# A change to a kernel

A Trainium2 kernel in Tile for eight cores. Each change is traced through the code before it is run; then its result is given, and at the end why.

## The inputs

From the reference program:

~~~python
D_MODEL = 1024
BATCH = 1
SEQ = 512
DEPTH = 1
CHUNK = 64
Q_BLOCK = 64
ROPE_THETA = 500000.0
EPS = 1e-6
A_HEADS = 8
A_HEAD_DIM = 64
A_WIDTH = A_HEADS * A_HEAD_DIM
IDX_HEADS = 16
IDX_DIM = 64
TOPK_MAX = 256
B_HEADS = 4
B_HEAD_DIM = 128
B_WIDTH = B_HEADS * B_HEAD_DIM
CONV_WIDTH = 4
IN_SIZES = (
    A_WIDTH, A_WIDTH, A_WIDTH, A_WIDTH,
    IDX_HEADS * IDX_DIM, IDX_DIM, IDX_HEADS,
    B_WIDTH, B_WIDTH, B_WIDTH, B_WIDTH, B_WIDTH,
    B_HEADS, B_HEADS,
    D_MODEL, D_MODEL,
)
N_IN = sum(IN_SIZES)
kernel_name = 'hybrid_dsa_mlstm_gated_merge'
_drawn_inputs = setup_float32
def setup_float32(seed: int = 0) -> dict:
    key = jax.random.key(0)
    ks = jax.random.split(key, 12)
    f32 = jnp.float32
    x = jax.random.normal(ks[0], (BATCH, SEQ, D_MODEL), f32)
    norm_g = 1.0 + 0.05 * jax.random.normal(ks[1], (DEPTH, D_MODEL), f32)
    w_in = jax.random.normal(ks[2], (DEPTH, D_MODEL, N_IN), f32) * D_MODEL ** -0.5
    conv_w = jax.random.normal(ks[3], (DEPTH, CONV_WIDTH, 2 * B_WIDTH), f32) * CONV_WIDTH ** -0.5
    conv_b = 0.02 * jax.random.normal(ks[4], (DEPTH, 2 * B_WIDTH), f32)
    b_igate = 0.1 * jax.random.normal(ks[5], (DEPTH, B_HEADS), f32)
    b_fgate = 3.0 + 3.0 * jax.random.uniform(ks[6], (DEPTH, B_HEADS), f32)
    head_norm_g = 1.0 + 0.05 * jax.random.normal(ks[7], (DEPTH, B_WIDTH), f32)
    w_branch_a = jax.random.normal(ks[8], (DEPTH, A_WIDTH, D_MODEL), f32) * A_WIDTH ** -0.5
    w_branch_b = jax.random.normal(ks[9], (DEPTH, B_WIDTH, D_MODEL), f32) * B_WIDTH ** -0.5
    w_out = jax.random.normal(ks[10], (DEPTH, D_MODEL, D_MODEL), f32) * D_MODEL ** -0.5
    final_norm_g = 1.0 + 0.05 * jax.random.normal(ks[11], (D_MODEL,), f32)
    return {'x': x, 'norm_g': norm_g, 'w_in': w_in, 'conv_w': conv_w, 'conv_b': conv_b,
            'b_igate': b_igate, 'b_fgate': b_fgate, 'head_norm_g': head_norm_g,
            'w_branch_a': w_branch_a, 'w_branch_b': w_branch_b, 'w_out': w_out,
            'final_norm_g': final_norm_g}
def setup_float32(seed=0):
    import zlib
    import numpy as np
    out = dict(_drawn_inputs(seed))
    spreads = {}
    factors = {'conv_b': 8.0, 'b_igate': 8.0, 'head_norm_g': 3.752}
    for name, (base, spread) in spreads.items():
        noise = np.random.default_rng([zlib.crc32(name.encode()), seed]).standard_normal(out[name].shape)
        drawn = base * np.exp(spread * noise) if base else spread * noise
        out[name] = __import__('jax').numpy.asarray(drawn.astype(out[name].dtype))
    for name, factor in factors.items():
        out[name] = (out[name] * factor).astype(out[name].dtype)
    return out
def setup_inputs():
    return {k: jnp.asarray(v).astype(jnp.bfloat16) for k, v in setup_float32(0).items()}
~~~

## The kernel

This version passes the check below. Parts that the changes do not touch are left out, as marked.

~~~python
import numpy as np
import ml_dtypes
import concourse.bass as bass
import concourse.tile as tile
from concourse import mybir
BF = mybir.dt.bfloat16
F32 = mybir.dt.float32
ACT = mybir.ActivationFunctionType
OP = mybir.AluOpType
AX = mybir.AxisListType
GROUPS = [list(range(8))]
BIG = 1e30
NIT = 9
SPAN_LO, SPAN = 2.65, 4.4
O_AQ, O_AK, O_AV, O_AZ = 0, 512, 1024, 1536
O_IQ, O_IK, O_IW = 2048, 3072, 3136
O_BQ, O_BK, O_BV, O_BZ, O_BO = 3152, 3664, 4176, 4688, 5200
O_BI, O_GA, O_GB = 5712, 5720, 6744
NCF = 8 + 3 * NIT
def input_shard_spec():
    return {}
def _consts():
# ... lines 23 to 30 left out
    rot = np.zeros((128, 128), np.float32)
# ... lines 32 to 46 left out
    cf = np.zeros((8, 128, NCF), np.float32)
    s = np.arange(512)
    for S in range(8):
        adm[S] = np.where(s < 64 * (S + 1), 0.0, -BIG)
        t = 64 * S + np.arange(64)
        for st in range(4):
# ... lines 53 to 57 left out
        st = SPAN * 3.0 ** -(np.arange(NIT) + 1.0)
# ... lines 59 to 72 left out
def kernel(tc, ins, outs):
# ... lines 74 to 77 left out
    pid = nc.partition_id()
    with tc.sbuf_pool(name="per", bufs=1) as per, tc.sbuf_pool(name="wk", bufs=2) as wk, \
            tc.psum_pool(name="ps", bufs=8) as psp, tc.manual_schedule():
        def pp(shape, dt=F32):
            return psp.tile(shape, dt, name="pp", tag="pp", bufs=4)
        def pq(shape, dt=F32):
            return psp.tile(shape, dt, name="pq", tag="pq", bufs=3)
        def p1(shape, dt=F32):
            return psp.tile(shape, dt, name="p1", tag="p1", bufs=1)
        def T(shape, dt, name, tag=None):
            return per.tile(shape, dt, name=name, tag=tag or name)
        V, S, G, PE = nc.vector, nc.scalar, nc.gpsimd, nc.tensor
        def dep(inst, on):
            if on is not None:
                tc.add_manual_dep(inst.ins, on.ins.name,
                                  mybir.DependencyInfo(mybir.DependencyClass.Sync, mybir.DependencyReason.DATA), reason="after exchange")
            return inst
        def load(dst, src, eng=None, on=None):
            return dep((eng or nc.sync).dma_start(out=dst, in_=src), on)
        wv = w_in[0].rearrange("(k p) c -> p k c", p=128)
        def wload(dst, off, n, own=True, on=None):
            load(dst, wv[:, :, bass.ds(pid * n + off, n)] if own else wv[:, :, off:off + n], on=on)
        identt = T([128, 128], BF, "identt")
        S.dma_start(out=identt[:], in_=cst["ident"][:, :])
        grow = T([8, 128], BF, "grow")
        S.dma_start(out=grow[:], in_=ins["norm_g"][0, :].rearrange("(k p) -> k p", p=128))
# ... lines 104 to 106 left out
        rot, emat, trib = mats[:, 0:128], mats[:, 128:256], mats[:, 256:384]
# ... lines 108 to 121 left out
        AFT = T([128, 4, 3, 32], F32, "AFT")
# ... lines 123 to 125 left out
        bda = T([128, 4, 2, 64], BF, "bda")
        G.memset(bda[:], 0.0)
        xt = [T([128, 1024], BF, f"xt{k}") for k in range(4)]
        for k in range(4):
            load(xt[k][:], x[0, k * 128:(k + 1) * 128, :])
        w_iq = T([128, 8, 128], BF, "w_iq")
        wload(w_iq[:], O_IQ, 128)
        load(mats[:], cst["mats"][:, :])
        w_ik = T([128, 8, 2, 64], BF, "w_ik")
        wload(w_ik[:, :, 0, :], O_IK, 64, own=False)
        cs = T([128, 2, 512], BF, "cs")
        load(cs[:], cst["cs"][:, :, :])
        w_iw = T([128, 8, 16], BF, "w_iw")
        wload(w_iw[:], O_IW, 16, own=False)
        w_bif = T([128, 8, 8], BF, "w_bif")
        wload(w_bif[:], O_BI, 8, own=False)
        cf = T([128, NCF], F32, "cf")
        load(cf[:], cst["cf"][bass.ds(pid * 128, 128), :])
        load(gbias[:, 0:4], ins["b_igate"][0, :].unsqueeze(0).broadcast_to([128, 4]))
        load(gbias[:, 4:8], ins["b_fgate"][0, :].unsqueeze(0).broadcast_to([128, 4]))
        w_bqk = T([128, 8, 128], BF, "w_bqk")
        wload(w_bqk[:], O_BQ, 128)
        load(rowsm[0:4, :], ins["conv_w"][0][:, bass.ds(pid * 128, 128)])
        load(rowsm[4:5, :], ins["conv_b"][:, bass.ds(pid * 128, 128)])
        load(rowsm[5:6, 64:128], ins["head_norm_g"][:, bass.ds(pid * 64, 64)])
        ones_f = T([128, 128], F32, "ones_f")
        V.memset(ones_f[:], 1.0)
        ones_b = T([128, 128], BF, "ones_b")
# ... lines 154 to 159 left out
        LN = T([96, 128], F32, "LN")
# ... lines 161 to 167 left out
        gf = T([128, 8], F32, "gf")
        pg = pq([128, 8], BF)
        PE.transpose(pg[:], grow[:], ident[0:8, 0:8])
        V.tensor_copy(out=gf[:], in_=pg[:])
        xg = T([128, 8, 512], BF, "xg")
        ss = T([128, 4], F32, "ss")
        sqj = T([128, 1024], BF, "sqj")
        for k in range(4):
            S.activation(sqj[:], xt[k][:], ACT.Square, accum_out=ss[:, k:k + 1])
        pts = [[pp([128, 4, 256], BF) for _ in range(2)] for _ in range(2)]
        for hf in range(2):
            for t2 in range(2):
                for kt in ((4, 5, 6, 7, 0, 1, 2, 3) if hf and t2 else range(8)):
                    PE.transpose(pts[hf][kt // 4][:, kt % 4, t2 * 128:(t2 + 1) * 128], xt[2 * hf + t2][:, kt * 128:(kt + 1) * 128], ident)
            for kt in range(8):
                d_, s_ = xg[:, kt, hf * 256:hf * 256 + 256], pts[hf][kt // 4][:, kt % 4, :]
                if hf == 0 or kt < 4:
                    V.tensor_scalar(out=d_, in0=s_, scalar1=gf[:, kt:kt + 1], scalar2=None, op0=OP.mult)
                else:
                    S.activation(d_, s_, ACT.Copy, scale=gf[:, kt:kt + 1])
        def proj(p, w, src, c0=0, n=512, ks=range(8)):
            for kt in ks:
                PE.matmul(p, w(kt), src[:, kt, c0:c0 + n], start=kt == 0, stop=kt == 7)
        def flat(w):
            return lambda kt: w[:, kt].rearrange("p a d -> p (a d)")
        qi = T([128, 512], BF, "qi")
        wq_ = lambda kt: w_iq[:, kt, :]
        piq = [pq([128, 256]) for _ in range(2)]
        prr = [pp([128, 256]) for _ in range(2)]
        raw = [T([128, 256], BF, f"raw{h}") for h in range(2)]
        rt = [[T([128, 256], BF, f"rt{h}{a}") for a in range(2)] for h in range(2)]
        dg = T([128, 4, 128], BF, "dg")
        S.activation(ss[:], ss[:], ACT.Ln, scale=1.0 / 1024, bias=epsb[:, 0:1])
        S.activation(ss[:], ss[:], ACT.Exp, scale=-0.5)
        for k in range(4):
            V.tensor_scalar(out=dg[:, k], in0=ident, scalar1=ss[:, k:k + 1], scalar2=None, op0=OP.mult)
        proj(piq[0][:], wq_, xg, 0, 256)
        S.copy(raw[0][:], piq[0][:])
        kperm = (4, 5, 0, 6, 1, 7, 2, 3)
        for i, kt in enumerate(kperm):
            PE.matmul(piq[1][:], wq_(kt), xg[:, kt, 256:512], start=i == 0, stop=i == 7)
        PE.matmul(prr[0][:], rot, raw[0][:], start=True, stop=True)
        S.copy(raw[1][:], piq[1][:])
        G.tensor_copy(out=w_ik[:, :, 1, :], in_=w_ik[:, :, 0, :])
# ... lines 212 to 223 left out
        G.tensor_copy(out=identf[:], in_=ident)
        G.tensor_copy(out=trif[:], in_=trib)
# ... lines 226 to 230 left out
        with tc.collective(replica_groups=GROUPS, shared_outs=[bdq[:]], sems=1, stream="i") as cc:
            (s0,) = cc.sems
            n = 0
            for h in range(2):
                n += cc.remote_dma_broadcast_einops(bdq[64 * h:64 * h + 64, :, h, :], qi[64 * h:64 * h + 64, :], remote_sem=s0,
                                                    rearrange="R p (S t) -> S p R t")
            cc.wait_inc(s0, n, acquire=[bdq[:]])
            e1 = cc.last_trigger
        rbc = T([128, 512], BF, "rbc")
        S.copy(rbc[:], prb[:])
        rawk = T([128, 512], BF, "rawk")
        S.copy(rawk[:], pik[:])
        piw = pq([128, 8, 2])
        for kt in range(8):
            PE.matmul(piw[:].rearrange("p a b -> p (a b)"), xo2[:, kt].rearrange("p a t -> p (a t)"), w_iw[:, kt, :], start=kt == 0, stop=kt == 7)
        prk = pp([128, 512])
        PE.matmul(prk[:], rot, rawk[:], start=True, stop=True)
        pg8 = pq([128, 4, 8])
        for st in range(4):
            for kt in range(8):
                PE.matmul(pg8[:, st, :], xg[:, kt, st * 128:(st + 1) * 128], w_bif[:, kt, :], start=kt == 0, stop=kt == 7)
        psm = p1([128, 8], BF)
        PE.transpose(psm[:], rowsm[:], ident[0:8, 0:8])
        pbqk = pq([128, 512])
        wbq_ = lambda kt: w_bqk[:, kt, :]
        proj(pbqk[:], wbq_, xg, ks=range(4))
        csr = T([128, 2, 512], BF, "csr")
        V.tensor_tensor(out=csr[:], in0=cs[:], in1=rbc[:].unsqueeze(1).broadcast_to([128, 2, 512]), op=OP.mult)
        ki = T([128, 512], BF, "ki")
        rk = [T([128, 512], BF, f"rk{a}") for a in range(2)]
        wsel = T([128, 8], F32, "wsel")
        wtmp = T([128, 8], F32, "wtmp")
        V.tensor_tensor(out=rk[0][:], in0=rawk[:], in1=csr[:, 0, :], op=OP.mult)
        V.tensor_tensor(out=rk[1][:], in0=prk[:], in1=csr[:, 1, :], op=OP.mult)
        V.tensor_tensor(out=ki[:], in0=rk[0][:], in1=rk[1][:], op=OP.add)
        V.tensor_scalar(out=wtmp[:], in0=piw[:, :, 1], scalar1=cf[:, 1:2], scalar2=None, op0=OP.mult)
        V.scalar_tensor_tensor(out=wsel[:], in0=piw[:, :, 0], scalar=cf[:, 0:1], in1=wtmp[:], op0=OP.mult, op1=OP.add)
        gT = T([128, 4, 8], F32, "gT")
        V.tensor_tensor(out=gT[:], in0=pg8[:], in1=ss[:].unsqueeze(2).broadcast_to([128, 4, 8]), op=OP.mult)
        wd = T([128, 8, 128], BF, "wd")
        V.tensor_scalar(out=wd[:, 0, :], in0=emat, scalar1=wsel[:, 0:1], scalar2=None, op0=OP.mult)
        V.tensor_tensor(out=gT[:], in0=gT[:], in1=gbias[:].unsqueeze(1).broadcast_to([128, 4, 8]), op=OP.add)
        for a in range(1, 8):
            if a % 2:
                S.activation(wd[:, a, :], emat, ACT.Copy, scale=wsel[:, a:a + 1])
            else:
                V.tensor_scalar(out=wd[:, a, :], in0=emat, scalar1=wsel[:, a:a + 1], scalar2=None, op0=OP.mult)
        smf = T([128, 8], F32, "smf")
        cbh = T([128, 2], F32, "cbh")
        V.tensor_copy(out=smf[:], in_=psm[:])
        V.tensor_scalar(out=cbh[:], in0=smf[:, 4:6], scalar1=0.5, scalar2=None, op0=OP.mult)
        fa = T([128, 4, 4], F32, "fa")
        S.activation(fa[:], gT[:, :, 4:8], ACT.Abs)
        S.activation(fa[:], fa[:], ACT.Exp, scale=-1.0)
        S.activation(fa[:], fa[:], ACT.Ln, bias=1.0)
        lfT = T([128, 4, 4], F32, "lfT")
        hT = T([128, 8, 512], BF, "hT")
        cdg = T([128, 4, 128], BF, "cdg")
        def hmul(kt, eng=None):
            (eng or V).tensor_tensor(out=hT[:, kt, :], in0=xg[:, kt, :], in1=rbc[:], op=OP.mult)
        for kt in range(3):
            hmul(kt, G)
        for tap in range(4):
            G.tensor_scalar(out=cdg[:, tap], in0=ident, scalar1=smf[:, tap:tap + 1], scalar2=None, op0=OP.mult)
        w_qk = T([128, 8, 128], BF, "w_qk")
        wload(w_qk[:], O_AQ, 128, on=e1)
        admb = T([128, 512], BF, "admb")
        load(admb[:], cst["adm"][bass.ds(pid, 1), :].broadcast_to([128, 512]))
        R = T([96, 256], F32, "R")
        load(R[:], cst["sel"][:, :])
        cm = T([128, 256], BF, "cm")
        load(cm[:], cst["cm"][bass.ds(pid * 128, 128), :])
        w_v = T([128, 8, 2, 64], BF, "w_v")
        wload(w_v[:, :, 0, :], O_AV, 64)
        wload(w_v[:, :, 1, :], O_BV, 64)
        w_bo = T([128, 8, 64], BF, "w_bo")
        wload(w_bo[:], O_BO, 64)
        w_z = T([128, 8, 2, 64], BF, "w_z")
        wload(w_z[:, :, 0, :], O_AZ, 64)
        wload(w_z[:, :, 1, :], O_BZ, 64)
        w_ga = T([128, 8, 128], BF, "w_ga")
        wload(w_ga[:], O_GA, 128)
        w_gb = T([128, 8, 128], BF, "w_gb")
        wload(w_gb[:], O_GB, 128)
        wa = T([128, 4, 1024], BF, "wa")
        load(wa[:], ins["w_branch_a"][0].rearrange("(k p) c -> p k c", p=128))
        wb = T([128, 4, 1024], BF, "wb")
        load(wb[:], ins["w_branch_b"][0].rearrange("(k p) c -> p k c", p=128))
        wo = T([128, 8, 1024], BF, "wo")
        wov = ins["w_out"][0].rearrange("(k p) c -> p k c", p=128)
        xr = T([128, 512], BF, "xr")
        fng = T([128, 512], BF, "fng")
        for nh in range(2):
            load(xr[64 * nh:64 * nh + 64, :], x[0, bass.ds(pid * 64, 64), nh * 512:nh * 512 + 512])
            load(fng[64 * nh:64 * nh + 64, :], ins["final_norm_g"][nh * 512:nh * 512 + 512].unsqueeze(0).broadcast_to([64, 512]))
        load(wo[:, 0:4, :], wov[:, 0:4, :])
        prs, rls = {}, {}
        def sc_front(r):
            prs[r] = pp([128, 512])
            PE.matmul(prs[r][:], bdq[:, r].rearrange("p h t -> p (h t)"), ki[:], start=True, stop=True)
            rls[r] = wk.tile([128, 512], BF, name="rl", bufs=4)
            if r in (1, 2, 4, 5, 7):
                S.activation(rls[r][:], prs[r][:], ACT.Relu)
            else:
                V.tensor_scalar(out=rls[r][:], in0=prs[r][:], scalar1=0.0, scalar2=None, op0=OP.max)
        def sc_back(r):
            PE.matmul(psc[:], wd[:, r, :], rls[r][:], start=r == 0, stop=r == 7)
        for kt in (3, 4):
            hmul(kt, G)
        rawq = T([128, 512], BF, "rawq")
        rq = [T([128, 512], BF, f"rq{a}") for a in range(2)]
        AFs = T([96, 512], F32, "AFs")
        M = T([96, 512], F32, "M")
        psc = pq([128, 512])
        sc_front(0)
        V.scalar_tensor_tensor(out=lfT[:], in0=gT[:, :, 4:8], scalar=0.0, in1=fa[:], op0=OP.min, op1=OP.subtract)
        sc_front(1)
        sc_front(2)
        V.tensor_copy(out=pre[:, 1], in_=lfT[:, 0])
        V.tensor_tensor(out=pre[:, 2], in0=lfT[:, 0], in1=lfT[:, 1], op=OP.add)
        V.tensor_tensor(out=pre[:, 3], in0=pre[:, 2], in1=lfT[:, 2], op=OP.add)
        sc_back(0)
        sc_front(3)
# ... lines 354 to 363 left out
        for r in (5, 6, 7):
            sc_back(r)
        S.preload_act_table_set("exp_and_others")
        pF = p1([128, 4, 4])
        PE.matmul(pF[:], trif[:], lfT[:], start=True, stop=False)
        PE.matmul(pF[:], ones_f[:], pre[:], start=False, stop=True)
        proj(pbqk[:], wbq_, xg, ks=range(4, 8))
        st6 = T([128, 6], F32, "st6")
        V.bn_stats(out=st6[:], in_=psc[:])
        mv = T([128, 2], F32, "mv")
        V.bn_aggr(out=mv[:], in_=st6[:])
        sd = T([128, 1], F32, "sd")
        G.tensor_tensor(out=sd[:], in0=mv[:, 1:2], in1=half[:], op=OP.pow)
        scm = T([128, 512], F32, "scm")
        V.tensor_tensor(out=scm[:], in0=psc[:], in1=admb[:], op=OP.add)
        V.tensor_copy(out=AFT[:, :, 2, 0:4], in_=pF[:])
        V.tensor_tensor(out=AFT[:, :, 0:2, 0:4], in0=gT[:, :, 0:4].unsqueeze(2).broadcast_to([128, 4, 2, 4]),
                        in1=AFT[:, :, 2:3, 0:4].broadcast_to([128, 4, 2, 4]), op=OP.subtract)
        hmul(5, G)
        pexp = T([128, 4, 4, 64], F32, "pexp")
        qk = T([128, 512], BF, "qk")
        vv = T([128, 2, 4, 64], BF, "vv")
        qka_all = T([128, 8, 512], BF, "qka_all")
        va_all = T([128, 8, 4, 64], BF, "va_all")
        qkb = T([128, 512], BF, "qkb")
        pcb = T([128, 512], F32, "pcb")
        th = T([128, 512], F32, "th")
        qkb_all = T([128, 8, 512], BF, "qkb_all")
        vb_all = T([128, 8, 4, 64], BF, "vb_all")
        zz = T([128, 512], BF, "zz")
        bo = T([64, 512], BF, "bo")
        ga = T([128, 512], BF, "ga")
        gb = T([128, 512], BF, "gb")
        thz = T([128, 512], F32, "thz")
        azd = T([128, 8, 64], BF, "azd")
        bzd = T([128, 8, 64], BF, "bzd")
        bod = T([128, 8, 64], BF, "bod")
        ga_all = T([128, 8, 64], BF, "ga_all")
        gb_all = T([128, 8, 64], BF, "gb_all")
        X = {}
        def bexp(b):
            pd = pp([128, 2, 256])
            for i in range(2):
                st = 2 * b + i
                PE.matmul(pd[:, i, :], AFs[0:64, st * 128:(st + 1) * 128], R[0:64, :], start=True, stop=False)
                PE.matmul(pd[:, i, :], ident, cm[:, st * 64:st * 64 + 64].unsqueeze(1).broadcast_to([128, 4, 64]), start=False, stop=True)
            X["pd", b] = pd
        def bexp2(b):
            S.activation(pexp[:, 2 * b:2 * b + 2].rearrange("p s j t -> p (s j t)"), X["pd", b][:].rearrange("p s c -> p (s c)"), ACT.Exp, bias=lnsc[:])
        pAF = p1([96, 512])
        for st in range(4):
            PE.matmul(pAF[:, st * 128:(st + 1) * 128], AFT[:, st].rearrange("p a b -> p (a b)"), identf[:], start=True, stop=True)
        pqk = pq([128, 512])
        wqk_ = lambda kt: w_qk[:, kt, :]
        proj(pqk[:], wqk_, xg, ks=range(4))
        pc = pq([128, 512])
        pv = pq([128, 4, 2, 64])
        sp = T([128, 4, 4, 64], BF, "sp")
        psss = []
        pls = []
        def a0():
            S.copy(AFs[:], pAF[:])
            for tap in range(4):
                PE.matmul(pc[:], cdg[:, tap], u[:, tap:tap + 512], start=tap == 0, stop=tap == 3)
            proj(pqk[:], wqk_, xg, ks=range(4, 8))
            for st in range(4):
                for kt in range(8):
                    PE.matmul(pv[:, st].rearrange("p a d -> p (a d)"), xg[:, kt, st * 128:(st + 1) * 128], w_v[:, kt].rearrange("p a d -> p (a d)"), start=kt == 0, stop=kt == 7)
            X["pbo"] = pp([64, 512])
            proj(X["pbo"][:], lambda kt: w_bo[:, kt, :], hT)
        def v0():
            V.tensor_tensor(out=u[:, 3:515], in0=pbqk[:], in1=rbc[:], op=OP.mult)
        def a1():
            S.activation(pcb[:], pc[:], ACT.Identity, bias=smf[:, 4:5])
        def v1():
            V.tensor_tensor_scan(out=M[32:36, :], data0=AFs[32:36, :], data1=AFs[32:36, :], initial=0.0, op0=OP.max, op1=OP.max)
            for b, src in ((32, M), (64, AFs)):
                G.tensor_tensor(out=R[b:b + 4, :].rearrange("p (j t) -> p j t", j=4), in0=R[b:b + 4, :].rearrange("p (j t) -> p j t", j=4),
                                in1=src[b:b + 4, bass.ds(pid * 64, 64)].unsqueeze(1).broadcast_to([4, 4, 64]), op=OP.mult)
            G.memset(AFs[32:36, :], -1.0)
        def a2():
            S.activation(th[:], pcb[:], ACT.Tanh, scale=0.5)
        def v3():
            V.scalar_tensor_tensor(out=qkb[:], in0=th[:], scalar=1.0, in1=pcb[:], op0=OP.add, op1=OP.mult)
            with tc.collective(replica_groups=GROUPS, shared_outs=[qkb_all[:]], sems=1, stream="i") as cc:
                (s0,) = cc.sems
                n = cc.remote_dma_broadcast_einops(qkb_all[:], qkb[:], remote_sem=s0, repeat="R p t -> S p R t")
                cc.wait_inc(s0, n, acquire=[qkb_all[:]])
        def a3():
            S.activation(rawq[:], pqk[:], ACT.Copy, scale=cf[:, NCF - 1:NCF])
            X["prq"] = pp([128, 512])
            PE.matmul(X["prq"][:], rot, rawq[:], start=True, stop=True)
            G.tensor_tensor(out=rq[0][:], in0=rawq[:], in1=csr[:, 0, :], op=OP.mult)
            bexp(0)
            bexp(1)
            X["pz"] = p1([128, 512])
            proj(X["pz"][:], flat(w_z), hT)
            for b in range(2):
                pss = pq([128, 2, 4, 64])
                for i in range(2):
                    st = 2 * b + i
                    for j in range(4):
                        PE.matmul(pss[:, i, j, :], qkb_all[:, 4 + j, st * 128:st * 128 + 128], qkb_all[:, j, bass.ds(pid * 64, 64)], start=True, stop=True)
                psss.append(pss)
        def v4():
            V.tensor_tensor(out=rq[1][:], in0=X["prq"][:], in1=csr[:, 1, :], op=OP.mult)
        def a4():
            S.activation(bo[:], X["pbo"][:], ACT.Tanh, scale=0.5)
        def v5():
            V.tensor_tensor(out=qk[:], in0=rq[0][:], in1=rq[1][:], op=OP.add)
            with tc.collective(replica_groups=GROUPS, shared_outs=[qka_all[:]], sems=1, stream="i") as cc:
                (s0,) = cc.sems
                n = cc.remote_dma_broadcast_einops(qka_all[:], qk[:], remote_sem=s0, repeat="R p t -> S p R t")
                cc.wait_inc(s0, n, acquire=[qka_all[:]])
        def a5():
            bexp2(0)
        def v6():
            V.tensor_tensor(out=vv[:].rearrange("p a s d -> p s a d"), in0=pv[:],
                            in1=ss[:].unsqueeze(2).unsqueeze(3).broadcast_to([128, 4, 2, 64]), op=OP.mult)
            with tc.collective(replica_groups=GROUPS, shared_outs=[va_all[:], vb_all[:], bod[:]], sems=1, stream="i") as cc:
                (s0,) = cc.sems
                n = 0
                for h in range(2):
                    n += cc.remote_dma_broadcast_einops(bod[64 * h:64 * h + 64], bo[:], remote_sem=s0, rearrange="R p (S t) -> S p R t")
                n += cc.remote_dma_broadcast_einops(vb_all[:], vv[:, 1], remote_sem=s0, repeat="R p a t -> S p R a t")
                n += cc.remote_dma_broadcast_einops(va_all[:], vv[:, 0], remote_sem=s0, repeat="R p a t -> S p R a t")
                cc.wait_inc(s0, n, acquire=[va_all[:], vb_all[:], bod[:]])
                X["e2b"] = cc.last_trigger
            load(wo[:, 4:8, :], wov[:, 4:8, :], on=X["e2b"])
            for h in range(2):
                q = slice(64 * h, 64 * h + 64)
                G.tensor_copy(out=bda[q, :, h, :], in_=qka_all[q, 0:4, bass.ds(pid * 64, 64)])
        def a6():
            bexp2(1)
            for j in range(4):
                pl = pp([128, 512])
                PE.matmul(pl[:], bda[:, j].rearrange("p h t -> p (h t)"), qka_all[:, 4 + j, :], start=True, stop=False)
                pls.append(pl)
        def a7():
            S.activation(thz[:], X["pz"][:], ACT.Tanh, scale=0.5)
        def v8():
            V.tensor_tensor(out=sp[:, 0:2], in0=psss[0][:], in1=pexp[:, 0:2], op=OP.mult)
            V.tensor_tensor(out=sp[:, 2:4], in0=psss[1][:], in1=pexp[:, 2:4], op=OP.mult)
        fill_a = {0: a0, 1: a1, 2: a2, 3: a3, 4: a4, 5: a5, 6: a6, 7: a7}
        fill_v = {0: v0, 1: v1, 3: v3, 4: v4, 5: v5, 6: v6, 8: v8}
        T12 = wk.tile([128, 2], F32, name="T12")
        V.scalar_tensor_tensor(out=T12[:], in0=cf[:, 5:7], scalar=sd[:], in1=mv[:, 0:1].broadcast_to([128, 2]), op0=OP.mult, op1=OP.add)
        tab = T([128, 3 * NIT], F32, "tab")
        jv = T([128, 512], BF, "jv")
        ja = T([128, 512], BF, "ja")
        j2 = T([128, 2], F32, "j2")
        for it in range(NIT):
            cnt = wk.tile([128, 2], F32, name="cnt")
            S.activation(ja[:], scm[:], ACT.Sign, scale=-1.0, bias=T12[:, 1:2], accum_out=cnt[:, 1:2])
            V.tensor_scalar(out=jv[:], in0=scm[:], scalar1=T12[:, 0:1], scalar2=None, op0=OP.is_lt, op1=OP.add, accum_out=cnt[:, 0:1])
            if it == 0:
                V.tensor_scalar(out=tab[:], in0=cf[:, 7:NCF - 1], scalar1=sd[:], scalar2=None, op0=OP.mult)
            T12c = wk.tile([128, 2], F32, name="T12c")
            V.tensor_tensor(out=T12c[:], in0=T12[:], in1=tab[:, NIT + 2 * it:NIT + 2 * it + 2], op=OP.add)
            if it == NIT - 1:
                V.tensor_tensor(out=T12c[:], in0=T12c[:], in1=cf[:, 2:3].broadcast_to([128, 2]), op=OP.add)
            if it in fill_v:
                fill_v[it]()
            if it in fill_a:
                fill_a[it]()
            nb = wk.tile([128, 1], F32, name="nb")
            V.scalar_tensor_tensor(out=j2[:], in0=cnt[:], scalar=1.0, in1=cf[:, 3:5], op0=OP.mult, op1=OP.is_le, accum_out=nb[:])
            T12 = wk.tile([128, 2], F32, name="T12")
            V.scalar_tensor_tensor(out=T12[:], in0=nb[:].broadcast_to([128, 2]), scalar=tab[:, it:it + 1], in1=T12c[:], op0=OP.mult, op1=OP.add)
        mb = T([128, 512], BF, "mb")
        V.tensor_scalar(out=mb[:], in0=scm[:], scalar1=T12[:, 0:1], scalar2=-BIG, op0=OP.is_lt, op1=OP.mult)
        for j in range(4):
            PE.matmul(pls[j][:], ident, mb[:], start=False, stop=True)
        pnm = pq([128, 256])
        PE.matmul(pnm[:], LN[:], R[:], start=True, stop=True)
        V.scalar_tensor_tensor(out=thz[:], in0=thz[:], scalar=1.0, in1=X["pz"][:], op0=OP.add, op1=OP.mult)
        G.tensor_scalar(out=zz[:], in0=thz[:], scalar1=cbh[:, 1:2], scalar2=None, op0=OP.mult)
        with tc.collective(replica_groups=GROUPS, shared_outs=[azd[:], bzd[:]], sems=1, stream="i") as cc:
            (s0,) = cc.sems
            n = 0
            for h in range(2):
                q = slice(64 * h, 64 * h + 64)
                for d_, s_ in ((bzd, zz[64:128, :]), (azd, zz[0:64, :])):
                    n += cc.remote_dma_broadcast_einops(d_[q], s_, remote_sem=s0, rearrange="R p (S t) -> S p R t")
            cc.wait_inc(s0, n, acquire=[azd[:], bzd[:]])
        mx, sm, Ps = {}, {}, {}
        def vmax(j):
            mx[j] = wk.tile([128, 1], F32, name="mx", bufs=4)
            V.tensor_reduce(mx[j][:], pls[j][:], axis=AX.X, op=OP.max, negate=True)
        def aexp(j):
            Ps[j] = wk.tile([128, 512], BF, name="P", bufs=4)
            sm[j] = wk.tile([128, 1], F32, name="sm", bufs=4)
            S.activation(Ps[j][:], pls[j][:], ACT.Exp, bias=mx[j][:], accum_out=sm[j][:])
        po = p1([128, 4, 64])
        PTs, ppts, dgs = {}, {}, {}
        def vdga(j):
            V.reciprocal(sm[j][:], sm[j][:])
            dgs[j] = wk.tile([128, 128], BF, name="dga", bufs=4)
            V.tensor_scalar(out=dgs[j][:], in0=ident, scalar1=sm[j][:], scalar2=0.5, op0=OP.mult, op1=OP.mult)
        def trans(j):
            ppts[j] = pp([128, 4, 128])
            for st in range(4):
                PE.matmul(ppts[j][:, st, :], Ps[j][:, st * 128:(st + 1) * 128], dgs[j][:], start=True, stop=True)
        def evac(j, eng):
            PTs[j] = wk.tile([128, 4, 128], BF, name="PT", bufs=4)
            if eng is S:
                S.copy(PTs[j][:], ppts[j][:])
            else:
                V.tensor_copy(out=PTs[j][:], in_=ppts[j][:])
        def pvm(j):
            for h in range(2):
                for st in range(4):
                    PE.matmul(po[64 * h:64 * h + 64, j, :], va_all[:, 2 * j + h, st, :], PTs[j][:, st, 64 * h:64 * h + 64], start=st == 0, stop=st == 3)
        sgo = T([128, 4, 64], F32, "sgo")
        for h in range(2):
            q = slice(64 * h, 64 * h + 64)
            G.tensor_scalar(out=sgo[q], in0=bod[q, h::2, :], scalar1=1.0, scalar2=None, op0=OP.add)
        vmax(0)
        aexp(0)
        vmax(1)
        aexp(1)
        pga = pp([128, 512])
        wga_ = lambda kt: w_ga[:, kt, :]
        wgb_ = lambda kt: w_gb[:, kt, :]
        proj(pga[:], wga_, hT, ks=range(5))
        vdga(0)
        trans(0)
        vmax(2)
        aexp(2)
        proj(pga[:], wga_, hT, ks=range(5, 8))
        vdga(1)
        trans(1)
        vmax(3)
        aexp(3)
        pnum = pq([128, 4, 64])
        for j in range(4):
            for hf in range(2):
                for st in range(4):
                    PE.matmul(pnum[64 * hf:64 * hf + 64, j, :], vb_all[:, 2 * j + hf, st, :], sp[:, st, j, :], start=st == 0, stop=st == 3)
        vdga(2)
        trans(2)
        pden = pq([128, 256])
        for st in range(4):
            PE.matmul(pden[:], ones_b[:], sp[:, st].rearrange("p j t -> p (j t)"), start=st == 0, stop=st == 3)
        y = T([128, 256], BF, "y")
        V.tensor_tensor(out=y[:], in0=pnum[:].rearrange("p j t -> p (j t)"), in1=sgo[:].rearrange("p j t -> p (j t)"), op=OP.mult)
        vdga(3)
        trans(3)
        pmu = pq([128, 256])
        PE.matmul(pmu[:], mean_b[:], y[:], start=True, stop=True)
        pgb = pp([128, 512])
        proj(pgb[:], wgb_, hT)
        S.activation(ga[:], pga[:], ACT.Tanh, scale=0.5)
# ... lines 617 to 622 left out
        V.tensor_tensor(out=yc[:], in0=y[:], in1=pmu[:], op=OP.subtract)
# ... lines 624 to 627 left out
        V.scalar_tensor_tensor(out=e2[:], in0=e2[:], scalar=2e-38, in1=d2[:], op0=OP.max, op1=OP.max)
# ... lines 629 to 634 left out
        V.tensor_tensor(out=e2[:], in0=pvar[:], in1=e2[:], op=OP.add)
        with tc.collective(replica_groups=GROUPS, shared_outs=[ga_all[:], gb_all[:]], sems=1, stream="i") as cc:
            (s0,) = cc.sems
            n = cc.remote_dma_broadcast_einops(ga_all[:], ga[:], remote_sem=s0, rearrange="R p (S t) -> S p R t")
            n += cc.remote_dma_broadcast_einops(gb_all[:], gb[:], remote_sem=s0, rearrange="R p (S t) -> S p R t")
            cc.wait_inc(s0, n, acquire=[ga_all[:], gb_all[:]])
        rv = T([128, 256], F32, "rv")
        S.activation(rv[:], e2[:], ACT.Ln)
# ... lines 643 to 646 left out
        G.tensor_copy(out=ematf[:], in_=emat)
# ... lines 648 to 660 left out
        V.tensor_tensor(out=hb[:].rearrange("p j t -> p (j t)"), in0=ycz[:].rearrange("p j t -> p (j t)"), in1=rv[:], op=OP.mult)
        sga = T([128, 512], F32, "sga", tag="xt0")
        sgb = T([128, 512], F32, "sgb", tag="xt1")
        G.tensor_scalar(out=sga[:], in0=ga_all[:].rearrange("p r t -> p (r t)"), scalar1=1.0, scalar2=0.5, op0=OP.add, op1=OP.mult)
        G.tensor_scalar(out=sgb[:], in0=gb_all[:].rearrange("p r t -> p (r t)"), scalar1=1.0, scalar2=0.5, op0=OP.add, op1=OP.mult)
# ... lines 666 to 674 left out
        V.tensor_tensor(out=mga[:].rearrange("p m t -> p (m t)"), in0=pya[:].rearrange("p m t -> p (m t)"), in1=sga[:], op=OP.mult)
# ... lines 676 to 692 left out
        V.scalar_tensor_tensor(out=fo[:], in0=pf[:], scalar=fr[:], in1=fng[:], op0=OP.mult, op1=OP.mult)
        fo_all = T([128, 8, 512], BF, "fo_all", tag="hT")
        with tc.collective(replica_groups=GROUPS, shared_outs=[fo_all[:]], sems=1, stream="i") as cc:
            (s0,) = cc.sems
            n = cc.remote_dma_broadcast_einops(fo_all[:], fo[:], remote_sem=s0, repeat="R p c -> S p R c")
            cc.wait_inc(s0, n, acquire=[fo_all[:]])
        for nh in range(2):
            (nc.sync if nh else nc.scalar).dma_start(out=out[0].rearrange("(r t) d -> t r d", r=8)[:, :, nh * 512:(nh + 1) * 512], in_=fo_all[64 * nh:64 * nh + 64])
~~~

## The check

Each version is built for the chip and then run in the instruction-level simulator with its race detector on. The run must end, and the outputs must be finite and agree with the reference within bounds. A version can fail by a data race, a semaphore race, a deadlock, NaN or inf, wrong values, a read of memory that it has not written, or a refusal by the build. The simulator fills memory that was never written with NaN and refuses most reads of bytes that still belong to an earlier tile. Tile gives a tile its slot at its first write; tiles of one tag take their slots in the order in which the code first writes them, while other ready work may be reordered; a deadlock over slots is found when the kernel is built.

## Change 1, to the kernel above

~~~diff
--- before.py
+++ after.py
@@ -143,8 +143,8 @@
         load(cf[:], cst["cf"][bass.ds(pid * 128, 128), :])
         load(gbias[:, 0:4], ins["b_igate"][0, :].unsqueeze(0).broadcast_to([128, 4]))
         load(gbias[:, 4:8], ins["b_fgate"][0, :].unsqueeze(0).broadcast_to([128, 4]))
-        w_bqk = T([128, 8, 128], BF, "w_bqk")
-        wload(w_bqk[:], O_BQ, 128)
+        w_qk = T([128, 8, 128], BF, "w_qk")
+        wload(w_qk[:], O_AQ, 128)
         load(rowsm[0:4, :], ins["conv_w"][0][:, bass.ds(pid * 128, 128)])
         load(rowsm[4:5, :], ins["conv_b"][:, bass.ds(pid * 128, 128)])
         load(rowsm[5:6, 64:128], ins["head_norm_g"][:, bass.ds(pid * 64, 64)])
@@ -185,9 +185,9 @@
                     V.tensor_scalar(out=d_, in0=s_, scalar1=gf[:, kt:kt + 1], scalar2=None, op0=OP.mult)
                 else:
                     S.activation(d_, s_, ACT.Copy, scale=gf[:, kt:kt + 1])
-        def proj(p, w, src, c0=0, n=512, ks=range(8)):
+        def proj(p, w, src, c0=0, n=512, ks=range(8), last=7):
             for kt in ks:
-                PE.matmul(p, w(kt), src[:, kt, c0:c0 + n], start=kt == 0, stop=kt == 7)
+                PE.matmul(p, w(kt), src[:, kt, c0:c0 + n], start=kt == 0, stop=kt == last)
         def flat(w):
             return lambda kt: w[:, kt].rearrange("p a d -> p (a d)")
         qi = T([128, 512], BF, "qi")
@@ -251,9 +251,9 @@
                 PE.matmul(pg8[:, st, :], xg[:, kt, st * 128:(st + 1) * 128], w_bif[:, kt, :], start=kt == 0, stop=kt == 7)
         psm = p1([128, 8], BF)
         PE.transpose(psm[:], rowsm[:], ident[0:8, 0:8])
-        pbqk = pq([128, 512])
-        wbq_ = lambda kt: w_bqk[:, kt, :]
-        proj(pbqk[:], wbq_, xg, ks=range(4))
+        pqk = pq([128, 512])
+        wqk_ = lambda kt: w_qk[:, kt, :]
+        proj(pqk[:], wqk_, xg, ks=range(4))
         csr = T([128, 2, 512], BF, "csr")
         V.tensor_tensor(out=csr[:], in0=cs[:], in1=rbc[:].unsqueeze(1).broadcast_to([128, 2, 512]), op=OP.mult)
         ki = T([128, 512], BF, "ki")
@@ -292,8 +292,8 @@
             hmul(kt, G)
         for tap in range(4):
             G.tensor_scalar(out=cdg[:, tap], in0=ident, scalar1=smf[:, tap:tap + 1], scalar2=None, op0=OP.mult)
-        w_qk = T([128, 8, 128], BF, "w_qk")
-        wload(w_qk[:], O_AQ, 128, on=e1)
+        w_bqk = T([128, 8, 128], BF, "w_bqk")
+        wload(w_bqk[:], O_BQ, 128, on=e1)
         admb = T([128, 512], BF, "admb")
         load(admb[:], cst["adm"][bass.ds(pid, 1), :].broadcast_to([128, 512]))
         R = T([96, 256], F32, "R")
@@ -313,7 +313,6 @@
         w_gb = T([128, 8, 128], BF, "w_gb")
         wload(w_gb[:], O_GB, 128)
         wa = T([128, 4, 1024], BF, "wa")
-        load(wa[:], ins["w_branch_a"][0].rearrange("(k p) c -> p k c", p=128))
         wb = T([128, 4, 1024], BF, "wb")
         load(wb[:], ins["w_branch_b"][0].rearrange("(k p) c -> p k c", p=128))
         wo = T([128, 8, 1024], BF, "wo")
@@ -323,7 +322,6 @@
         for nh in range(2):
             load(xr[64 * nh:64 * nh + 64, :], x[0, bass.ds(pid * 64, 64), nh * 512:nh * 512 + 512])
             load(fng[64 * nh:64 * nh + 64, :], ins["final_norm_g"][nh * 512:nh * 512 + 512].unsqueeze(0).broadcast_to([64, 512]))
-        load(wo[:, 0:4, :], wov[:, 0:4, :])
         prs, rls = {}, {}
         def sc_front(r):
             prs[r] = pp([128, 512])
@@ -367,7 +365,8 @@
         pF = p1([128, 4, 4])
         PE.matmul(pF[:], trif[:], lfT[:], start=True, stop=False)
         PE.matmul(pF[:], ones_f[:], pre[:], start=False, stop=True)
-        proj(pbqk[:], wbq_, xg, ks=range(4, 8))
+        proj(pqk[:], wqk_, xg, ks=range(4, 8))
+        S.activation(rawq[:], pqk[:], ACT.Copy, scale=cf[:, NCF - 1:NCF])
         st6 = T([128, 6], F32, "st6")
         V.bn_stats(out=st6[:], in_=psc[:])
         mv = T([128, 2], F32, "mv")
@@ -413,51 +412,75 @@
         pAF = p1([96, 512])
         for st in range(4):
             PE.matmul(pAF[:, st * 128:(st + 1) * 128], AFT[:, st].rearrange("p a b -> p (a b)"), identf[:], start=True, stop=True)
-        pqk = pq([128, 512])
-        wqk_ = lambda kt: w_qk[:, kt, :]
-        proj(pqk[:], wqk_, xg, ks=range(4))
-        pc = pq([128, 512])
+        prq = pp([128, 512])
+        PE.matmul(prq[:], rot, rawq[:], start=True, stop=True)
+        pbqk = pq([128, 512])
+        proj(pbqk[:], lambda kt: w_bqk[:, kt, :], hT, ks=(0, 1, 2, 3, 4, 6, 7, 5), last=5)
         pv = pq([128, 4, 2, 64])
+        for st in range(4):
+            for kt in range(8):
+                PE.matmul(pv[:, st].rearrange("p a d -> p (a d)"), xg[:, kt, st * 128:(st + 1) * 128], w_v[:, kt].rearrange("p a d -> p (a d)"), start=kt == 0, stop=kt == 7)
         sp = T([128, 4, 4, 64], BF, "sp")
         psss = []
         pls = []
         def a0():
             S.copy(AFs[:], pAF[:])
-            for tap in range(4):
-                PE.matmul(pc[:], cdg[:, tap], u[:, tap:tap + 512], start=tap == 0, stop=tap == 3)
-            proj(pqk[:], wqk_, xg, ks=range(4, 8))
-            for st in range(4):
-                for kt in range(8):
-                    PE.matmul(pv[:, st].rearrange("p a d -> p (a d)"), xg[:, kt, st * 128:(st + 1) * 128], w_v[:, kt].rearrange("p a d -> p (a d)"), start=kt == 0, stop=kt == 7)
-            X["pbo"] = pp([64, 512])
-            proj(X["pbo"][:], lambda kt: w_bo[:, kt, :], hT)
         def v0():
-            V.tensor_tensor(out=u[:, 3:515], in0=pbqk[:], in1=rbc[:], op=OP.mult)
-        def a1():
-            S.activation(pcb[:], pc[:], ACT.Identity, bias=smf[:, 4:5])
+            V.tensor_tensor(out=rq[0][:], in0=rawq[:], in1=csr[:, 0, :], op=OP.mult)
+            V.tensor_tensor(out=rq[1][:], in0=prq[:], in1=csr[:, 1, :], op=OP.mult)
         def v1():
+            V.tensor_tensor(out=qk[:], in0=rq[0][:], in1=rq[1][:], op=OP.add)
+            with tc.collective(replica_groups=GROUPS, shared_outs=[qka_all[:]], sems=1, stream="i") as cc:
+                (s0,) = cc.sems
+                n = cc.remote_dma_broadcast_einops(qka_all[:], qk[:], remote_sem=s0, repeat="R p t -> S p R t")
+                cc.wait_inc(s0, n, acquire=[qka_all[:]])
+        def v2():
             V.tensor_tensor_scan(out=M[32:36, :], data0=AFs[32:36, :], data1=AFs[32:36, :], initial=0.0, op0=OP.max, op1=OP.max)
             for b, src in ((32, M), (64, AFs)):
                 G.tensor_tensor(out=R[b:b + 4, :].rearrange("p (j t) -> p j t", j=4), in0=R[b:b + 4, :].rearrange("p (j t) -> p j t", j=4),
                                 in1=src[b:b + 4, bass.ds(pid * 64, 64)].unsqueeze(1).broadcast_to([4, 4, 64]), op=OP.mult)
             G.memset(AFs[32:36, :], -1.0)
         def a2():
+            S.copy(u[:, 3:515], pbqk[:])
+            X["pc"] = pq([128, 512])
+            for tap in range(4):
+                PE.matmul(X["pc"][:], cdg[:, tap], u[:, tap:tap + 512], start=tap == 0, stop=tap == 3)
+            X["pbo"] = pp([64, 512])
+            proj(X["pbo"][:], lambda kt: w_bo[:, kt, :], hT)
+            bexp(0)
+            bexp(1)
+        def v3():
+            V.tensor_tensor(out=vv[:].rearrange("p a s d -> p s a d"), in0=pv[:],
+                            in1=ss[:].unsqueeze(2).unsqueeze(3).broadcast_to([128, 4, 2, 64]), op=OP.mult)
+            with tc.collective(replica_groups=GROUPS, shared_outs=[va_all[:], vb_all[:]], sems=1, stream="i") as cc:
+                (s0,) = cc.sems
+                n = cc.remote_dma_broadcast_einops(vb_all[:], vv[:, 1], remote_sem=s0, repeat="R p a t -> S p R a t")
+                n += cc.remote_dma_broadcast_einops(va_all[:], vv[:, 0], remote_sem=s0, repeat="R p a t -> S p R a t")
+                cc.wait_inc(s0, n, acquire=[va_all[:], vb_all[:]])
+            for h in range(2):
+                q = slice(64 * h, 64 * h + 64)
+                G.tensor_copy(out=bda[q, :, h, :], in_=qka_all[q, 0:4, bass.ds(pid * 64, 64)])
+        def a4():
+            S.activation(pcb[:], X["pc"][:], ACT.Identity, bias=smf[:, 4:5])
+            for j in range(4):
+                pl = pp([128, 512])
+                PE.matmul(pl[:], bda[:, j].rearrange("p h t -> p (h t)"), qka_all[:, 4 + j, :], start=True, stop=False)
+                pls.append(pl)
+            X["pz"] = p1([128, 512])
+            proj(X["pz"][:], flat(w_z), hT)
+        def a5():
             S.activation(th[:], pcb[:], ACT.Tanh, scale=0.5)
-        def v3():
+        def v6():
+            S.activation(bo[:], X["pbo"][:], ACT.Tanh, scale=0.5)
             V.scalar_tensor_tensor(out=qkb[:], in0=th[:], scalar=1.0, in1=pcb[:], op0=OP.add, op1=OP.mult)
-            with tc.collective(replica_groups=GROUPS, shared_outs=[qkb_all[:]], sems=1, stream="i") as cc:
+            with tc.collective(replica_groups=GROUPS, shared_outs=[qkb_all[:], bod[:]], sems=1, stream="i") as cc:
                 (s0,) = cc.sems
                 n = cc.remote_dma_broadcast_einops(qkb_all[:], qkb[:], remote_sem=s0, repeat="R p t -> S p R t")
-                cc.wait_inc(s0, n, acquire=[qkb_all[:]])
-        def a3():
-            S.activation(rawq[:], pqk[:], ACT.Copy, scale=cf[:, NCF - 1:NCF])
-            X["prq"] = pp([128, 512])
-            PE.matmul(X["prq"][:], rot, rawq[:], start=True, stop=True)
-            G.tensor_tensor(out=rq[0][:], in0=rawq[:], in1=csr[:, 0, :], op=OP.mult)
-            bexp(0)
-            bexp(1)
-            X["pz"] = p1([128, 512])
-            proj(X["pz"][:], flat(w_z), hT)
+                for h in range(2):
+                    n += cc.remote_dma_broadcast_einops(bod[64 * h:64 * h + 64], bo[:], remote_sem=s0, rearrange="R p (S t) -> S p R t")
+                cc.wait_inc(s0, n, acquire=[qkb_all[:], bod[:]])
+                X["e3"] = cc.last_trigger
+            load(wa[:], ins["w_branch_a"][0].rearrange("(k p) c -> p k c", p=128), on=X["e3"])
             for b in range(2):
                 pss = pq([128, 2, 4, 64])
                 for i in range(2):
@@ -465,47 +488,13 @@
                     for j in range(4):
                         PE.matmul(pss[:, i, j, :], qkb_all[:, 4 + j, st * 128:st * 128 + 128], qkb_all[:, j, bass.ds(pid * 64, 64)], start=True, stop=True)
                 psss.append(pss)
-        def v4():
-            V.tensor_tensor(out=rq[1][:], in0=X["prq"][:], in1=csr[:, 1, :], op=OP.mult)
-        def a4():
-            S.activation(bo[:], X["pbo"][:], ACT.Tanh, scale=0.5)
-        def v5():
-            V.tensor_tensor(out=qk[:], in0=rq[0][:], in1=rq[1][:], op=OP.add)
-            with tc.collective(replica_groups=GROUPS, shared_outs=[qka_all[:]], sems=1, stream="i") as cc:
-                (s0,) = cc.sems
-                n = cc.remote_dma_broadcast_einops(qka_all[:], qk[:], remote_sem=s0, repeat="R p t -> S p R t")
-                cc.wait_inc(s0, n, acquire=[qka_all[:]])
-        def a5():
+        def a7():
             bexp2(0)
-        def v6():
-            V.tensor_tensor(out=vv[:].rearrange("p a s d -> p s a d"), in0=pv[:],
-                            in1=ss[:].unsqueeze(2).unsqueeze(3).broadcast_to([128, 4, 2, 64]), op=OP.mult)
-            with tc.collective(replica_groups=GROUPS, shared_outs=[va_all[:], vb_all[:], bod[:]], sems=1, stream="i") as cc:
-                (s0,) = cc.sems
-                n = 0
-                for h in range(2):
-                    n += cc.remote_dma_broadcast_einops(bod[64 * h:64 * h + 64], bo[:], remote_sem=s0, rearrange="R p (S t) -> S p R t")
-                n += cc.remote_dma_broadcast_einops(vb_all[:], vv[:, 1], remote_sem=s0, repeat="R p a t -> S p R a t")
-                n += cc.remote_dma_broadcast_einops(va_all[:], vv[:, 0], remote_sem=s0, repeat="R p a t -> S p R a t")
-                cc.wait_inc(s0, n, acquire=[va_all[:], vb_all[:], bod[:]])
-                X["e2b"] = cc.last_trigger
-            load(wo[:, 4:8, :], wov[:, 4:8, :], on=X["e2b"])
-            for h in range(2):
-                q = slice(64 * h, 64 * h + 64)
-                G.tensor_copy(out=bda[q, :, h, :], in_=qka_all[q, 0:4, bass.ds(pid * 64, 64)])
-        def a6():
+        def a8():
+            S.activation(thz[:], X["pz"][:], ACT.Tanh, scale=0.5)
             bexp2(1)
-            for j in range(4):
-                pl = pp([128, 512])
-                PE.matmul(pl[:], bda[:, j].rearrange("p h t -> p (h t)"), qka_all[:, 4 + j, :], start=True, stop=False)
-                pls.append(pl)
-        def a7():
-            S.activation(thz[:], X["pz"][:], ACT.Tanh, scale=0.5)
-        def v8():
-            V.tensor_tensor(out=sp[:, 0:2], in0=psss[0][:], in1=pexp[:, 0:2], op=OP.mult)
-            V.tensor_tensor(out=sp[:, 2:4], in0=psss[1][:], in1=pexp[:, 2:4], op=OP.mult)
-        fill_a = {0: a0, 1: a1, 2: a2, 3: a3, 4: a4, 5: a5, 6: a6, 7: a7}
-        fill_v = {0: v0, 1: v1, 3: v3, 4: v4, 5: v5, 6: v6, 8: v8}
+        fill_a = {0: a0, 2: a2, 4: a4, 5: a5, 7: a7, 8: a8}
+        fill_v = {0: v0, 1: v1, 2: v2, 3: v3, 6: v6}
         T12 = wk.tile([128, 2], F32, name="T12")
         V.scalar_tensor_tensor(out=T12[:], in0=cf[:, 5:7], scalar=sd[:], in1=mv[:, 0:1].broadcast_to([128, 2]), op0=OP.mult, op1=OP.add)
         tab = T([128, 3 * NIT], F32, "tab")
@@ -546,6 +535,9 @@
                 for d_, s_ in ((bzd, zz[64:128, :]), (azd, zz[0:64, :])):
                     n += cc.remote_dma_broadcast_einops(d_[q], s_, remote_sem=s0, rearrange="R p (S t) -> S p R t")
             cc.wait_inc(s0, n, acquire=[azd[:], bzd[:]])
+            e4 = cc.last_trigger
+        load(wo[:, 0:4, :], wov[:, 0:4, :], on=e4)
+        load(wo[:, 4:8, :], wov[:, 4:8, :])
         mx, sm, Ps = {}, {}, {}
         def vmax(j):
             mx[j] = wk.tile([128, 1], F32, name="mx", bufs=4)
@@ -588,11 +580,13 @@
         proj(pga[:], wga_, hT, ks=range(5))
         vdga(0)
         trans(0)
+        V.tensor_tensor(out=sp[:, 0:2], in0=psss[0][:], in1=pexp[:, 0:2], op=OP.mult)
         vmax(2)
         aexp(2)
         proj(pga[:], wga_, hT, ks=range(5, 8))
         vdga(1)
         trans(1)
+        V.tensor_tensor(out=sp[:, 2:4], in0=psss[1][:], in1=pexp[:, 2:4], op=OP.mult)
         vmax(3)
         aexp(3)
         pnum = pq([128, 4, 64])
~~~

### Trace

1. Hunks in order.
 - Loads: `w_qk` (O_AQ) goes early with no `on`; `w_bqk` (O_BQ) goes late with `on=e1`. `proj` gains `last`.
 - The early `pq` accumulator is now `pqk`; its second half, and `rawq`, come after `pF`.
 - `wa` and `wo` loads leave the load block; `wa` returns behind `X["e3"]`, `wo` behind `e4`.
 - Before the loop: `prq` (pp), `pbqk` (pq, from `hT`, kt order ending in 5), `pv` (pq).
 - Fills are rearranged: v0, v1, v2, a2, v3, a4, a5, v6, a7, a8. `bod` moves to the `qkb_all` exchange.
 - The two `sp` products move behind `trans(0)` and `trans(1)`.
 - Pool tags: pp has 4 slots, pq 3, p1 1; each tile is at most one 2 KiB bank.

2. Names and first writers. `rawq` and `rq` are made before `psc`, ahead of the new `S.activation(rawq[:], pqk[:], ...)`. `w_qk` is loaded whole before `proj(pqk...)`, and `w_bqk` before `proj(pbqk...)`. `wqk_` is defined with `pqk`. `wa` and `wo` get all their parts: wa whole, wo 0:4 and 4:8. These close.

3. Does `pbqk` carry the right scale? Before, `xg` was multiplied by `rbc` in `v0`. Now the source is `hT`, which `hmul` makes as `xg*rbc`, and `S.copy(u[:, 3:515], pbqk[:])` only casts. The same product results, apart from rounding order. For `ks=(0,1,2,3,4,6,7,5), last=5`, start falls on kt 0 and stop on kt 5, the last issued. `hmul` of 0 to 5 is printed; 6 and 7 are in left-out lines. The old a0 read all of `hT` for `pbo`, so they are made before that point, and no unprinted code stands between the `pbqk` site and a0. Closed.

4. Does `qk` still carry its scale? `rawq` is from `xg`; `csr` is `cs*rbc`; `rq[0]` and `rq[1]` use `csr`. Unchanged, with V in place of G for `rq[0]`. V reads `rawq` and `csr` in SBUF, and one PSUM input (`prq`) for `rq[1]`. Legal.

5. Slots of pq: piw, pg8 and pqk take A, B and C.
 - `psc` takes A after `wsel` and `wtmp` read piw; `pbqk` takes B after `gT` reads pg8; `pv` takes C after `rawq` reads pqk.
 - `X["pc"]` takes A after bn_stats and `scm` read psc.
 - In v6, pss 0 takes B after `S.copy(u...)` in a2, and pss 1 takes C after `vv` in v3.
 - `pnm` takes A after `pcb` in a4. `pnum` needs pss 0 released: `sp[:, 0:2]` stands after `trans(0)`, before it. `pden` gets the slot of pss 1 after `sp[:, 2:4]`.
 Every release precedes its need, so pq closes.

6. p1: `pF`, then `pAF` (freed by `S.copy(AFs...)` in a0), then `X["pz"]` in a4, then `po` after the last read of `pz` by the V `thz` line. Those waits run forwards.

7. Slots of pp. The Relu reads free prs 4 to 7. First writes after them, in code order: `prq`, `X["pbo"]`, `pd` 0, `pd` 1 (a2), then four `pl` in a4, all live until `aexp`. Four slots hold prq, pbo, pd 0 and pd 1.
 - pl 0 needs one release: prq's last read is `rq[1]` in v0. Available.
 - pl 1: pbo is read by `S.activation(bo[:], X["pbo"][:], ...)` in v6. S reaches it without needing pl. Late but available.
 - pl 2: pd 0 is read by `bexp2(0)` in a7, S at it 7. Available.
 - pl 3: pd 1 is read by `bexp2(1)` in a8, S at it 8.
 The four pl tiles need all four slots, so no other slot can serve pl 3.

8. Can S reach `bexp2(1)`? a8 reads:
 `S.activation(thz[:], X["pz"][:], ACT.Tanh, scale=0.5)` and then `bexp2(1)`.
 `thz` needs `proj(X["pz"][:], flat(w_z), hT)`. In a4 that stands after the loop over the four `pl`, on PE. The Trainium skill's PSUM page states that MATMULs start and complete in program order, and that ScalarE's queue is strict FIFO. So: pl 3 on PE waits for pd 1's release; pd 1's reader on S is behind `thz`; `thz` waits for pz; pz on PE is behind pl 3. The circle is closed.

9. Could something break the circle? The pz matmuls need only `w_z`, `hT` and pAF's p1 slot, so a scheduler that moved them ahead of pl 3 would open it. The whole body is under `tc.manual_schedule()`, whose name points to the written order, and the code splits its projections by hand to fit that order. The old code kept this safe: a3 issued `pz` before any `pl`, and a6 ran `bexp2(1)` before the `pl` loop. Both orderings were dropped together here. How far this mode reorders is not printed.

10. Would the other waits in the loop fail sooner? it 0 to it 7 on S and V need only `scm`, `T12`, `cnt`, `T12c`, `nb`, `tab`, `cf`, `sd` and fills. At it 4, PE sits at pl 1 until `bo` (it 6). At it 6, PE sits at pl 2 until a7. The v6 pss matmuls queue behind, and nothing on S or V before a8 reads them. So the first stop is pl 3 against `thz`.

11. Exchanges. `qka_all` is acquired before the bda copies and pl read it; `bda` is zeroed early and both halves are written in v3 before pl. `va_all` and `vb_all` are acquired in v3; `qkb_all` and `bod` in v6, before pss and `sgo`. Each exchange sums n over its own broadcasts and has its own sem. In v2, the M scan and the R products follow a0's AFs copy, and a2's `bexp` reads R and AFs after them. All of these close.

12. Weighing. Values, names, pq and p1 hold. The pp tag has a four-step circle of waits across PE and S that does not depend on timing if the written order is kept. A reordering of the pz matmuls would be the only way out. The forecast is a deadlock over the fourth `pl` slot, likely found when the kernel is built.

Verdict before the run: it deadlocks (chance of passing: 20 in 100).

### Result

The version deadlocked.

~~~text
concourse.bass_interp.DeadlockException: Deadlock detected!
Tile pp_690 (needed by I-691, InstMatmult from kernel.py::467) is waiting for a slot of tag 'pp' (without tag= or offset=, a tile's tag is its name) of pool 'ps' (bufs=4); all of that tag's slots are held by pp_652, pp_684, pp_686, pp_688.
If the tiles on a line above must be live at the same time, raise bufs= for their tag or give some of them another tag.
Core 0, ins I-693, InstMatmult from kernel.py::190 deadlocked waiting for instruction I-691, InstMatmult from kernel.py::467 to start in instruction I-693
Core 0, ins I-694, InstMatmult from kernel.py::190 deadlocked waiting for instruction I-693, InstMatmult from kernel.py::190 to start in instruction I-694
Core 0, ins I-695, InstMatmult from kernel.py::190 deadlocked waiting for instruction I-694, InstMatmult from kernel.py::190 to start in instruction I-695
Core 0, ins I-730, InstMatmult from kernel.py::489 deadlocked waiting for instruction I-700, InstMatmult from kernel.py::190 to start in instruction I-730
Core 0, ins I-731, InstMatmult from kernel.py::489 deadlocked waiting for instruction I-730, InstMatmult from kernels/tile_own_f
~~~

## Trying a fix

Steps 7 and 8 found this circle. `pp_690` is the fourth `pl`; its holders are `pd` 1 (`pp_652`) and three `pl` (`pp_684`, `pp_686`, `pp_688`). I-693 starts `pz`, behind I-691. The printed message is cut short. `pz` must precede the `pl` loop, as before the change.

~~~diff
--- before.py
+++ after.py
@@ -463,10 +463,10 @@
         def a4():
             S.activation(pcb[:], X["pc"][:], ACT.Identity, bias=smf[:, 4:5])
+            X["pz"] = p1([128, 512])
+            proj(X["pz"][:], flat(w_z), hT)
             for j in range(4):
                 pl = pp([128, 512])
                 PE.matmul(pl[:], bda[:, j].rearrange("p h t -> p (h t)"), qka_all[:, 4 + j, :], start=True, stop=False)
                 pls.append(pl)
-            X["pz"] = p1([128, 512])
-            proj(X["pz"][:], flat(w_z), hT)
         def a5():
             S.activation(th[:], pcb[:], ACT.Tanh, scale=0.5)
~~~

`pz` now waits only for `w_z`, `hT` and the `p1` slot that a0 frees. ScalarE can then run `thz` and `bexp2(1)`, which frees the slot for the fourth `pl`. No tile is added, and the later `pss`, `pnum` and `pden` waits run forwards. What remains is a fault that the deadlock hid, in the moved exchanges or the late `sp` products, or a wait in a left-out line. Each looks unlikely. Chance of passing: 85 in 100.

The patched version passed the check.

The run confirms the patch, though not on a chip. It cures the fault, adds no other order, and gives up only the placing of `pz` after `pl`. "`pz` must precede the `pl` loop" is too strong: `bexp2(1)` before `thz` in a8 would open the circle too, with `pz` left where it was; that was not run. "waits only for" omits the tensor queue: a2's matmuls come first. Slot waits in left-out lines were not traced; only the passing run speaks for them.

## Why change 1 failed

The deciding rule is that on an engine that a manual schedule orders, a wait for a slot holds back everything behind it on that engine's queue, so, where no other slot of the tag can serve, the instruction that releases the slot must not depend on that work. Here it rests on `bufs=4`, on the written order under `tc.manual_schedule()`, and on the message, in which I-693 waits for I-691 to start. Before the change a3 issued `pz` before any `pl`, and a6 ran `bexp2(1)` before its `pl` loop.

On a chip. The build stops while the instructions are being ordered, so no program exists and nothing reaches a chip.

The trace in hindsight. The forecast was right. Step 8 decided it, after step 7 counted the slots. Two slips did not bear on the forecast. Step 3 says that `xg` was multiplied by `rbc` in `v0`, but the old `v0` multiplied `pbqk`, the projection of `xg`; the factor goes by column, so the product is the same apart from rounding. Step 12 calls a reordering of the `pz` matmuls the only way out, but `bexp2(1)` moved ahead of `thz` on ScalarE would also have opened the circle. The `sc_front` calls for r = 4 to 7, on which step 7 rests, stand in left-out lines, as do the `hmul` calls of 6 and 7 in step 3. The result settles step 9's open doubt: the `pz` matmuls were not moved ahead of the fourth `pl`. The patched version passed, so no second fault was hidden from the check.

To carry over. When work is reordered under a manual schedule, check for each tile that needs a slot whether the instruction releasing that slot, or anything ahead of it on its own engine, waits for work queued behind that tile's first write.
